# A change to a kernel

A Trainium2 kernel in raw Bass. Each change is traced through the code before it is run; then its result is given, and at the end why.

## The inputs

From the reference program:

~~~python
D_MODEL = 1024
BATCH = 1
SEQ = 512
DEPTH = 1
DEC_BATCH = 8
DEC_SEQ = 1
PAST_LEN = 2048
PAGE_SIZE = 128
EPS = 1e-6
POOL_WINDOWS = (2, 4, 8, 16)
N_POOL_GROUPS = len(POOL_WINDOWS)
D_POOL = D_MODEL
POOL_GROUP = D_POOL // N_POOL_GROUPS
POOL_HIST = max(POOL_WINDOWS) - 1
ATT_GROUPS = ((128, 1), (512, 4), (2048, 16))
N_ATT_GROUPS = len(ATT_GROUPS)
N_SLOTS = 8
HEAD_DIM = 64
N_HEADS = N_ATT_GROUPS * N_SLOTS
D_ATT = N_HEADS * HEAD_DIM
D_ATT_OUT = N_SLOTS * HEAD_DIM
D_FF = 2816
CONV_W = 3
D_IN = D_POOL + 3 * D_ATT + 2 * D_MODEL
IN_SPLITS = (D_POOL, D_POOL + D_ATT, D_POOL + 2 * D_ATT, D_POOL + 3 * D_ATT, D_POOL + 3 * D_ATT + D_MODEL)
kernel_name = 'hybrid_pool_dilated_attn_convffn_step'
_drawn_inputs = setup_inputs
def setup_inputs(seed: int = 0) -> dict:
    key = jax.random.key(seed)
    ks = jax.random.split(key, 28)
    f32 = jnp.float32
    def nrm(k, shape, s=1.0):
        return jax.random.normal(k, shape, f32) * s
    def gain(k):
        return 1.0 + nrm(k, (DEPTH, D_MODEL), 0.05)
    L = [min(win, PAST_LEN) for win, _ in ATT_GROUPS]
    return {
        'x_prompt': nrm(ks[0], (BATCH, SEQ, D_MODEL)),
        'x_sample': nrm(ks[1], (DEC_BATCH, DEC_SEQ, D_MODEL)),
        'c_prompt': nrm(ks[2], (BATCH, D_MODEL)),
        'c_sample': nrm(ks[3], (DEC_BATCH, D_MODEL)),
        'cache_k_w128': nrm(ks[4], (DEPTH, DEC_BATCH, L[0], N_SLOTS, HEAD_DIM)),
        'cache_v_w128': nrm(ks[5], (DEPTH, DEC_BATCH, L[0], N_SLOTS, HEAD_DIM)),
        'cache_k_w512': nrm(ks[6], (DEPTH, DEC_BATCH, L[1], N_SLOTS, HEAD_DIM)),
        'cache_v_w512': nrm(ks[7], (DEPTH, DEC_BATCH, L[1], N_SLOTS, HEAD_DIM)),
        'cache_k_w2048': nrm(ks[8], (DEPTH, DEC_BATCH, L[2], N_SLOTS, HEAD_DIM)),
        'cache_v_w2048': nrm(ks[9], (DEPTH, DEC_BATCH, L[2], N_SLOTS, HEAD_DIM)),
        'state_pool': nrm(ks[10], (DEPTH, DEC_BATCH, POOL_HIST, D_POOL)),
        'state_conv': nrm(ks[11], (DEPTH, DEC_BATCH, CONV_W - 1, 2 * D_FF)),
        'w_ada': nrm(ks[12], (DEPTH, D_MODEL, 6 * D_MODEL), 0.5 * D_MODEL ** -0.5),
        'b_ada': nrm(ks[13], (DEPTH, 6 * D_MODEL), 0.01),
        'g_pre_mix': gain(ks[14]),
        'g_post_mix': gain(ks[15]),
        'g_pre_ffn': gain(ks[16]),
        'g_post_ffn': gain(ks[17]),
        'w_in': nrm(ks[18], (DEPTH, D_MODEL, D_IN), D_MODEL ** -0.5),
        'w_pool_map': nrm(ks[19], (DEPTH, N_POOL_GROUPS, POOL_GROUP, POOL_GROUP), POOL_GROUP ** -0.5),
        'pool_scale': 1.0 + nrm(ks[20], (DEPTH, D_POOL), 0.1),
        'w_proj_pool': nrm(ks[21], (DEPTH, D_POOL, D_MODEL), D_POOL ** -0.5),
        'w_proj_att': nrm(ks[22], (DEPTH, D_ATT_OUT, D_MODEL), D_ATT_OUT ** -0.5),
        'w_out': nrm(ks[23], (DEPTH, D_MODEL, D_MODEL), D_MODEL ** -0.5),
        'w_up': nrm(ks[24], (DEPTH, D_MODEL, 2 * D_FF), D_MODEL ** -0.5),
        'w_conv': nrm(ks[25], (DEPTH, CONV_W, 2 * D_FF), CONV_W ** -0.5),
        'b_conv': nrm(ks[26], (DEPTH, 2 * D_FF), 0.01),
        'w_down': nrm(ks[27], (DEPTH, D_FF, D_MODEL), D_FF ** -0.5),
    }
def setup_inputs(seed=0):
    import zlib
    import numpy as np
    out = dict(_drawn_inputs(seed))
    spreads = {}
    factors = {'b_ada': 3.604, 'g_post_mix': 4.027, 'g_post_ffn': 4.133, 'b_conv': 8.0}
    for name, (base, spread) in spreads.items():
        noise = np.random.default_rng([zlib.crc32(name.encode()), seed]).standard_normal(out[name].shape)
        drawn = base * np.exp(spread * noise) if base else spread * noise
        out[name] = jnp.asarray(drawn.astype(out[name].dtype))
    for name, factor in factors.items():
        out[name] = (out[name] * factor).astype(out[name].dtype)
    return out
~~~

## The kernel

This version passes the check below. Parts that the changes do not touch are left out, as marked.

~~~python
from contextlib import ExitStack
import concourse.bass as bass
from concourse import mybir
F32 = mybir.dt.float32
F32R = mybir.dt.float32r
BF16 = mybir.dt.bfloat16
ALU = mybir.AluOpType
ACT = mybir.ActivationFunctionType
AX_X = mybir.AxisListType.X
P = 128
D = 1024
KT = D // P
TP = 512
NB = 8
TC = TP + NB
HALF = TC // 2
NS, HD = 8, 64
DA = NS * HD
DILS = (1, 4, 16)
NG = len(DILS)
WINS = tuple(P * d for d in DILS)
PAIRS = NS // 2
NR = 4
POOL_HIST = 15
FF = 2816
FT = FF // P
EPS = 1e-6
NEG = -1e30
BIG = 3e38
NADA = 6 * KT
MC = NB + 1
PROMPT = NB
BLK = 8
RAW = 4
UW = BLK * P
TAIL = POOL_HIST + NB
PRW = 32 - NS + NB * 32
CONV_TAIL = 2 + NB
NU = 15
STEPS = 8
TURN = [
# ... lines 42 to 47 left out
ADA = [(2 * j, 8 + 2 * j) for j in range(4)] + [(4 * c, 4 * c + 2) for c in range(4, 12)]
SADA = 8
OADA = SADA + PAIRS
FIRST, MIDDLE = SADA // 2, OADA // 2
LATE = 12 - MIDDLE
UNITS = (
# ... lines 54 to 57 left out
N = {u: n for n, u in enumerate(UNITS)}
MID = [("map", 0), ("map", 1)] + [("pp", q) for q in range(8)] + [("pa", q) for q in range(4)]
SUMS = (
# ... lines 61 to 64 left out
SUM = {s: i for i, s in enumerate(SUMS)}
PLACE = {0: 0, 1: 1, 2: 2}
for n in range(3, len(UNITS)):
    if UNITS[n] == ("up", 0, 1):
        PLACE[n] = 3
# ... lines 70 to 73 left out
LAST = {n: max(m for m in PLACE if m < n and PLACE[m] == PLACE[n]) for n in PLACE if any(PLACE[m] == PLACE[n] for m in PLACE if m < n)}
LAST_ROWS = [(0, slice(0, D // 2)), (0, slice(D // 2, D)), (1, slice(0, D)), (2, slice(0, D)), (3, slice(0, D // 2)), (3, slice(D // 2, D))]
SPLITS = sorted(PLACE)
SPLIT = {n: i for i, n in enumerate(SPLITS)}
def tiles(x):
    return x.rearrange("(k p) n -> p k n", p=P)
def unit_cols(n):
    return 6 * P if UNITS[n][0] == "down" and UNITS[n][2] == 2 else UW
def program(nc, ins, outs):
# ... lines 83 to 85 left out
    scratch = nc.dram_tensor("sample_qkv", (3 * NG, NB, DA), F32, kind="Internal").ap()
    with ExitStack() as ctx:
        def sem(name):
            return ctx.enter_context(nc.semaphore(name))
        def psum(name, shape):
            return ctx.enter_context(nc.psum_tensor(name, shape, F32))
        top = [2048]
        def region(nbytes):
            at = top[0]
            top[0] = at + (nbytes + 31) // 32 * 32
            assert top[0] <= 229344, top[0]
            return at
        def put(name, shape, dt, at):
            return nc.alloc_sbuf_tensor_at(name, [P, *shape], dt, offset=at)
        def new(name, shape, dt=F32):
            n = 2 if dt == BF16 else 4
            for s in shape:
                n *= s
            return put(name, shape, dt, region(n))
        FULL = KT * TC * 4
        r_act = region(2 * FULL)
# ... lines 107 to 114 left out
        w_lo = [new(f"w_lo{i}", [UW], F32R) for i in range(2)]
        r_ff = top[0]
        r_z = region(2 * FULL)
        thp, tha = put("thp", [KT, TC], F32, r_z), put("tha", [KT, TC], F32, r_z + FULL)
# ... lines 119 to 121 left out
        r_u = region(FULL)
        uT = put("uT", [KT, TC], F32, r_u)
        mix_hi, mix_lo = act_hi, act_lo
        mix_rows = put("mix_rows", [4, D], F32, r_u)
        r_att = region(9 * TC * 4)
        qkvT = put("qkvT", [9, TC], F32, r_att)
        r_o = region(2 * PAIRS * TC * 4)
        o_hi, o_lo = put("o_hi", [PAIRS, TC], F32R, r_o), put("o_lo", [PAIRS, TC], F32R, r_o + PAIRS * TC * 4)
        ada_rows = new("ada_rows", [4, P])
        r_ada = region(4 * UW * 4)
        vec_rows = put("vec_rows", [3, P], F32, r_ada)
        hist_rows = put("hist_rows", [D], F32, r_ada + 2048)
        AW = KT * 2 * P * 4
        r_more = top[0]
        vN = new("vN", [NG, 4, P])
        kN = new("kN", [2, 4, P])
        assert r_more + AW <= top[0]
        ada_raw = [put(f"ada_first{i}", [KT // 2, 4 * P], F32, at)
                   for i, at in enumerate((r_act, r_act + AW, r_o, r_o + AW, r_att, r_att + AW, r_more, r_ada + AW))]
        ada_raw += [put(f"ada_mid{i}", [KT // 2, 4 * P], F32, r_ada + AW * i) for i in range(2)]
        ada_raw += [put(f"ada_last{i}", [KT // 2, 4 * P], F32, at + AW * (i % 2)) for i, at in enumerate((r_att, r_att, r_o, r_o, r_z, r_z, r_z + FULL, r_z + FULL))]
        def ada_slot(s):
            return ada_raw[s if s < SADA else 2 if s == SADA else 8 + s % 2 if s < OADA else 10 + (s - OADA) % 8]
        r_s = top[0]
        w_hi.append(put("w_hi2", [UW], F32R, r_more))
        w_lo.append(put("w_lo2", [UW], F32R, r_more + UW * 4))
        w_hi.append(put("w_hi3", [UW], F32R, r_ada + 8192))
        w_lo.append(put("w_lo3", [UW], F32R, r_ada + 8192 + UW * 4))
        S = new("S", [2, 2, 256])
        PT = new("PT", [2, 512])
        oU = new("oU", [2, TP])
        mask = new("mask", [4, P], BF16)
        region(1600)
        x_sq = put("x_sq", [2, D], F32, r_s)
        sq, ssq = put("sq", [2, TC], F32, r_s), put("ssq", [TC], F32, r_s + 2 * TC * 4)
        mixb, un = put("mixb", [2, TC], F32, r_s + 3 * TC * 4), put("un", [4, TP], F32, r_s + 3 * TC * 4)
        x_new_sq = put("x_new_sq", [2, D], F32, r_s)
        r_pw = region(2 * (16 + TP) * 4)
        pw = put("pw", [2, 16 + TP], F32, r_pw)
        mod = new("mod", [NADA, MC])
        siluT = new("siluT", [KT * MC + 32 - MC])
        own_head, own_sample = new("own_head", [NS]), new("own_sample", [NB])
        vec = new("vec", [3 * 88])
        a_m, a_f, gg_m, gg_f = (new(n, [KT, MC]) for n in ("a_m", "a_f", "gg_m", "gg_f"))
        ident, ones = new("ident", [P]), new("ones", [1])
        smpT = new("smpT", [PAIRS, 9, NB])
        u_tail = new("u_tail", [KT, TAIL])
        hist_sum = new("hist_sum", [KT, NB])
        inv_count = new("inv_count", [16])
        eps = new("eps", [1])
        nrm, x_sum, xn_sum = new("nrm", [6, 4 + NB]), new("x_sum", [5]), new("xn_sum", [4])
        mixS, sSq, sSum = new("mixS", [KT, NB]), new("sSq", [KT, NB]), new("sSum", [NB])
        ind4 = new("ind4", [2, 4])
        near = new("near", [TP])
        stat = new("stat", [2, 2, 2, 4])
        picked, stat_t = new("picked", [16, 4]), new("stat_t", [4, 2, 2])
        gap, wgt, share = new("gap", [2, 2, 4]), new("wgt", [2, 2, 4]), new("share", [2, 2, 4])
        total, rtotal = new("total", [2, 4]), new("rtotal", [2, 4])
        small = new("small", [KT, NB])
        seed = new("seed", [14])
        slots = [put(f"cached{i}", [4, DA], F32, at)
                 for i, at in enumerate((r_ada, r_ada + 8192, r_att, r_att + 8192, r_u, r_u + 8192))]
        kS = [slots[i] for i in (0, 1, 2, 3, 0, 1)]
        qB = [put(f"qB{i}", [4, DA], F32, r_more + 8192 * i) for i in range(2)]
# ... lines 186 to 208 left out
        hu_tail = put("hu_tail", [2 * FT, CONV_TAIL], F32, r_pw)
        conv_rows = put("conv_rows", [2 * NB, P], F32, r_ada)
        cst = put("cst", [2, NB * 2 * FT], F32, r_ada + 8192)
        hu_rows = put("hu_rows", [CONV_TAIL, P], F32, r_cv)
        acc = [psum("acc0", [P, 2, 512]), psum("acc1", [P, 2, 512])]
        psS = psum("psS", [P, 1024])
        psT = psum("psT", [P, 1024])
        psA, psM, psE = psS[:, 256:384], psS[:, 768:896], psS[:, 928:992]
        psO = psT[:, 512:768]
        psA_first, psM_first = ([psS[:, at + P * i:at + P * (i + 1)] for i in range(2)] for at in (0, 512))
        psR = acc[0][:, 0, 400:400 + 4 + NB]
        psA_late = [psS[:, 512 * (c % 2):512 * (c % 2) + P] if c < LATE - 1 else psT[:, 512:512 + P] for c in range(LATE)]
        psM_late = [psT[:, P * (c % 2):P * (c % 2 + 1)] for c in range(LATE)]
        def sums_of(c):
            return psA_first[c % 2] if c < FIRST else psA if c < MIDDLE else psA_late[c - MIDDLE]
        def turned_of(c):
            x = psM_first[c % 2] if c < FIRST else psM if c < MIDDLE else psM_late[c - MIDDLE]
            return x.rearrange("p (a b c) -> p a b c", a=2, b=2)[:, :, :, 0:MC]
        def four_tiles(x, c):
            lo, hi = ADA[c]
            return x[:, lo:lo + 2 * (hi - lo)].rearrange("p (a b) -> p a b", a=2)[:, :, 0:2]
        accv = [a[:, :, 0:HALF] for a in acc]
        psX, psN = psT[:, 512:1024], [psS[:, 512:1024], psT[:, 0:512]]
        rs_p, rs_s1 = psT[:, 0:TP], psT[:, TP:TP + NB]
        rs_s = nrm[:, 5, 4:].unsqueeze(1).to_broadcast([P, KT, NB])
        def halves(x):
            return x.rearrange("p (a b) -> p a b", a=2)
        def by_class(x):
            return x.rearrange("p (r a i) -> p a i r", r=NR, a=2)
        def in_time(x):
            return x.rearrange("p a (i r) -> p a i r", r=NR)
        def blk(x, i):
            return x[:, i * P:(i + 1) * P]
        def cls(x, r):
            return x[:, r * (TC // NR):r * (TC // NR) + P]
# ... lines 244 to 287 left out
        hu_turned, hu_rowed, y_turned, ys_turned, y_ready, ys_ready, y_out = (
            sem(x) for x in ("hu_turned", "hu_rowed", "y_turned", "ys_turned", "y_ready", "ys_ready", "y_out"))
        silu_zeroed, copy_done, rows_done = sem("silu_zeroed"), sem("copy_done"), sem("rows_done")
        block = ctx.enter_context(nc.Block())
        def done(eng, u):
            eng.wait_ge(unit_done, N[u] + 1)
        def evacuated(eng, s):
            eng.wait_ge(acc_free[SUM[s] % 2], SUM[s] // 2 + 1)
        @block.sync
        def _(sp):
            def unit(u, src):
                n = N[u]
                if n >= RAW and n - RAW in SPLIT:
                    sp.wait_ge(lo_ready, SPLIT[n - RAW] + 1)
                elif n >= RAW:
                    sp.wait_ge(unit_done, n - RAW + 1)
                sp.dma_start(raw[:, n % RAW, 0:unit_cols(n)].rearrange("p (k n) -> p k n", n=src.shape[-1]), src).then_inc(raw_full[n % RAW], 16)
            def block_of(w, at, cols=P):
                return tiles(w)[:, :, at:at + cols]
            def ada_load(s):
# ... lines 308 to 333 left out
            def shifted(g, kv):
                j, n = ((4, 1016), (16, 1022), (89, 736))[g]
                a = caches[g][kv][0].rearrange("b l s d -> b (l s d)")[:, DA:]
                o = outs["new"][g][kv][1][0].rearrange("b l s d -> b (l s d)")[:, 0:(WINS[g] - 1) * DA]
                return tuple(x.rearrange("b (e j n) -> b e j n", e=16, n=n) for x in (o, a)), j
            def copy(g, j):
                for kv in range(2):
                    (o, a), _ = shifted(g, kv)
                    sp.dma_start(o[:, :, j:j + 1, :], a[:, :, j:j + 1, :]).then_inc(copy_done, 16)
            def rows_of(p, g, kv):
                o = outs["new"][g][kv][0][0, 0].rearrange("t s d -> t (s d)")[:, (p + PAIRS) * P - DA:(p + PAIRS + 1) * P - DA]
                return o.rearrange("(i r) c -> i r c", r=NR) if g else o
            def store_v(p, g):
                sp.wait_ge(v_nat, p * NG + g + 1)
                sp.dma_start(rows_of(p, g, 1), vN[:, g, :, :] if g else vN[:, 0, 3, :]).then_inc(v_out[g], 16)
            def store_k(p, g):
                i = p * NG + g
                sp.wait_ge(k_nat, i + 1)
                sp.dma_start(rows_of(p, g, 0), kN[:, i % 2, :, :] if g else kN[:, i % 2, 0, :]).then_inc(k_out[i % 2], 16)
# ... lines 353 to 357 left out
            rows = lambda x: x.rearrange("a (m c) -> (a m) c", c=P)
            sp.dma_start(vec_rows[0:48, 0, :], rows(ins["b_ada"])).then_inc(vec_loaded, 16)
            for i, n in enumerate(("g_pre_mix", "g_post_mix", "g_pre_ffn", "g_post_ffn", "pool_scale")):
                sp.dma_start(vec_rows[48 + 8 * i:56 + 8 * i, 0, :], rows(ins[n])).then_inc(vec_loaded, 16)
            wc = rows(ins["w_conv"][0])
            sp.dma_start(vec_rows[0:88, 1, :], wc[0:88, :]).then_inc(vec_loaded, 16)
            sp.dma_start(vec_rows[0:44, 2, :], wc[88:132, :]).then_inc(vec_loaded, 16)
            sp.dma_start(vec_rows[44:88, 2, :], rows(ins["b_conv"])).then_inc(vec_loaded, 16)
            def pair_unit(n):
                _, p, k = UNITS[n]
                if k < 9:
                    g, part = divmod(k, 3)
                    at = p * P + (D + part * NG * DA + g * DA)
                elif k < 11:
                    at = p * 2 * P + (k - 9) * P
                else:
                    at = p * 2 * P + (D + 3 * NG * DA + (k - 11) // 2 * D + (k - 11) % 2 * P)
                unit(UNITS[n], block_of(w_in, at))
# ... lines 376 to 382 left out
            def cached(i, kv):
                g, h = divmod(i, 2)
                return caches[g][kv][0, 4 * h:4 * h + 4].rearrange("b (i e) s d -> i b e (s d)", e=DILS[g])[:, :, 0, :]
            def load_k(i):
                if i < 2:
                    sp.wait_ge(ada_done, OADA - 1 + i)
                if i == 2:
                    done(sp, ("map", 0, 0))
                if i >= 4:
                    sp.wait_ge(score_sum, i - 3)
                sp.dma_start(kS[i][:, :, :], cached(i, 0)).then_inc(kS_full[i % 4], 16)
            def load_v(i):
                if i < 2:
                    sp.wait_ge(prod_done, i + 3)
                else:
                    sp.wait_ge(score_sum, i + 1)
                sp.dma_start(vS[i][:, :, :], cached(i, 1)).then_inc(vS_full, 16)
# ... lines 400 to 436 left out
            def proj_pool(i):
                unit(("pp", i, 0), block_of(ins["w_proj_pool"][0], i * P))
            def proj_att(i):
                unit(("pa", i, 0), tiles(ins["w_proj_att"][0])[:, :, i * 2 * P:(i + 1) * 2 * P])
# ... lines 441 to 529 left out
            sp.dma_start(outs["y"][1].rearrange("b t n -> (b t) n"), ys_rows[0:NB, :]).then_inc(y_out, 16)
            sp.wait_ge(y_out, 16 * (len(LAST_ROWS) + 1))
            sp.wait_ge(rows_done, 16 * (2 + CONV_TAIL))
            sp.wait_ge(new_rows, 16 * 2 * NG)
# ... lines 534 to 542 left out
            def step(ins_):
                n[0] += 1
                ins_.then_inc(pool_step, 1)
                pool.wait_ge(pool_step, n[0])
# ... lines 547 to 607 left out
        def _(act):
            def split(n):
                if n not in SPLIT:
                    return
                act.wait_ge(raw_full[n % RAW], 16 * (n // RAW + 1))
                if n in LAST:
                    act.wait_ge(unit_done, LAST[n] + 1)
                if n == 2:
                    act.wait_ge(ada_done, SADA - 1)
                act.activation(w_hi[PLACE[n]][:, 0:unit_cols(n)], raw[:, n % RAW, 0:unit_cols(n)], ACT.Copy).then_inc(hi_ready, 1)
            def free(s):
                return acc_free[SUM[s] % 2]
            def of(s):
                return accv[SUM[s] % 2]
# ... lines 622 to 630 left out
            act.wait_ge(xs_turned, 1)
            act.activation(xsT[:, :, :], acc[0][:, 1, 256:256 + KT * NB].rearrange("p (a b) -> p a b", a=KT), ACT.Copy).then_inc(xs_out, 1)
            act.wait_ge(vec_turned, 1)
            act.activation(vec[:, :], acc[1][:, 1, 0:3 * 88], ACT.Copy).then_inc(vec_out, 1)
            def root(n):
                c = slice(0, 5 if n == 1 else 4 + NB)
                act.wait_ge(mean_ready, n)
                act.activation(nrm[:, 1, c], nrm[:, 0, c], ACT.Sqrt).then_inc(std_ready, 1)
# ... lines 639 to 651 left out
            def turned_weights(p, j):
                t = p * STEPS + j
                act.wait_ge(turned, t + 1)
                if t >= 2:
                    act.wait_ge(valued, t // 2)
                src, dst = (x.rearrange("p (h c n) -> p h c n", h=2, c=2)[:, :, 1 if j == 0 else 0:2, :] for x in (psT[:, 0:512], PT[:, t % 2, :]))
                act.activation(dst, src, ACT.Copy).then_inc(copied, 1)
            def exps(p, i):
                for j in (2 * i, 2 * i + 1):
                    t, lo = p * STEPS + j, P if j == 0 else 0
                    for h in range(2):
                        act.wait_ge(maxed, 2 * t + h + 1)
                        act.activation(S[:, t % 2, h, lo:], S[:, t % 2, h, lo:], ACT.Exp, bias=stat[:, j // 4, 0, h, j % 4:j % 4 + 1], scale=-1.0,
                                       accum_out=stat[:, j // 4, 1, h, j % 4:j % 4 + 1]).then_inc(expd, 1)
            def weights(p):
                act.wait_ge(gap_ready, p + 1)
                act.activation(wgt[:, :, :, :], gap[:, :, :, :], ACT.Exp).then_inc(wgt_ready, 1)
            def joined(p):
                act.wait_ge(o_joined, p + 1)
                act.activation(o_hi[:, p, 0:TP], oU[:, 0, :], ACT.Copy).then_inc(o_hid, 1)
# ... lines 672 to 730 left out
                def merged_hi(i):
                    act.wait_ge(merged, i + 1)
                    act.activation(act_hi[:, i, :], tha[:, i, :], ACT.Copy).then_inc(act_ready, 1)
# ... lines 734 to 749 left out
            def late_evac(c):
                act.wait_ge(ada_done, OADA + 2 * c + 2)
                act.wait_ge(folded, MIDDLE + c - 1)
                act.activation(ada_rows[:, c % 4, :], sums_of(MIDDLE + c), ACT.Copy).then_inc(ada_rowed, 1)
            def taken(s, m, n, gg, b, scale):
                if m >= 2:
                    act.wait_ge(ssqd, 7 * (n // 8) + m - 1)
                act.activation(halves(sq[:, m % 2, :]), of(s), ACT.Square, scale=scale).then_inc(squared, 1)
                if m >= 2:
                    act.wait_ge(mix_turned, n - 1)
                act.activation(halves(b[:, m % 2, :]), of(s), ACT.Identity, scale=gg[:, m, PROMPT:MC]).then_inc(mix_out, 1)
            def last_rows(n, dst):
                act.wait_ge(mix_turned, n)
                act.activation(dst[:, :, 7 * P:], psX.rearrange("p (a b) -> p a b", a=4), ACT.Copy).then_inc(rows_out, 1)
# ... lines 764 to 855 left out
        def _(dve):
            n = [0]
            def mark(ins_):
                n[0] += 1
                ins_.then_inc(dve_step, 1)
                return n[0]
            def mine():
                dve.wait_ge(dve_step, n[0])
            def split(n):
                if n not in SPLIT:
                    return
                dve.wait_ge(hi_ready, SPLIT[n] + 1)
                cols = unit_cols(n)
                if n in LAST:
                    dve.wait_ge(unit_done, LAST[n] + 1)
                dve.tensor_tensor(w_lo[PLACE[n]][:, 0:cols], raw[:, n % RAW, 0:cols], w_hi[PLACE[n]][:, 0:cols].bitcast(F32), ALU.subtract).then_inc(lo_ready, 1)
            def free(s):
                return acc_free[SUM[s] % 2]
            def of(s):
                return accv[SUM[s] % 2]
            def ada_evac(c):
                dve.wait_ge(ada_done, 2 * c + 2)
                if c >= 2:
                    dve.wait_ge(folded, c - 1)
                dve.tensor_copy(ada_rows[:, c % 4, :], sums_of(c)).then_inc(ada_rowed, 1)
            def modulation(c):
                dve.wait_ge(folded, c + 1)
                lo, hi = ADA[c]
                dst = mod[:, lo:lo + 2 * (hi - lo), :].rearrange("p (a b) m -> p a b m", a=2)[:, :, 0:2, :]
                dve.tensor_tensor(dst, turned_of(c), four_tiles(vec, c).unsqueeze(3).to_broadcast([P, 2, 2, MC]), ALU.add).then_inc(ada_out, 1)
            def gains(dst, k0, nk, scale0, g0, plus):
                v = vec[:, g0 + k0:g0 + k0 + nk].unsqueeze(2).to_broadcast([P, nk, MC])
                return dve.scalar_tensor_tensor(dst[:, k0:k0 + nk, :], mod[:, scale0 + k0:scale0 + k0 + nk, :], plus, v, ALU.add, ALU.mult)
            dve.memset(siluT[:, KT * MC:], 0.0).then_inc(silu_zeroed, 1)
            dve.wait_ge(c_tanhed, 1)
            dve.scalar_tensor_tensor(c_silu[0:MC, :], c_tanh[0:MC, :], 1.0, c_rows[0:MC, :], ALU.add, ALU.mult).then_inc(c_ready, 1)
            dve.wait_ge(pool_k, 1)
            bs, b2 = slice(0, NB * NS), slice(NB * NS, P)
            for r in (bs, b2):
                dve.tensor_reduce(own_head[r, :], ident[r, r].rearrange("p (b h) -> p h b", h=NS), AX_X, ALU.add)
                ins_ = dve.tensor_reduce(own_sample[r, :], ident[r, r].rearrange("p (b h) -> p b h", h=NS), AX_X, ALU.add)
            ins_.then_inc(masks_ready, 1)
            mark(dve.tensor_reduce(ind4[:, 0, :], ident[:, :].rearrange("p (a b) -> p b a", b=4), AX_X, ALU.add))
            mine()
            mark(dve.tensor_scalar(ind4[:, 1, :], ind4[:, 0, :], -NEG, NEG, ALU.mult, ALU.add))
            mine()
            mark(dve.tensor_copy(near[:, :].rearrange("p (i r) -> p i r", r=NR), ident[:, :].unsqueeze(2).to_broadcast([P, P, NR])))
            dve.wait_ge(pool_k, 2)
            m3 = mask[:, 3, :].rearrange("p (a b) -> p a b", b=4)
            mark(dve.tensor_tensor(m3, m3, ind4[:, 1, :].unsqueeze(1).to_broadcast([P, 32, 4]), ALU.add))
            mark(dve.memset(x_sum[:, :], 1.0))
            mine()
            for t in range(4):
                dve.wait_ge(x_loaded[t], 16)
                if t >= 2:
                    dve.wait_ge(x_summed, t - 1)
                dve.tensor_tensor_reduce(x_sq[:, t % 2, :], x_rows[:, t, :], x_rows[:, t, :], 1.0, 0.0, ALU.mult, ALU.add,
                                         x_sum[:, t:t + 1]).then_inc(x_summed, 1)
            dve.wait_ge(xs_loaded, 16)
            dve.wait_ge(x_summed, 3)
            dve.tensor_tensor_reduce(x_sq[0:NB, 0, :], xs_rows[0:NB, :], xs_rows[0:NB, :], 1.0, 0.0, ALU.mult, ALU.add, x_sum[0:NB, 4:5]).then_inc(x_summed, 1)
            def inverse_root(n):
                c = slice(0, 5 if n == 1 else 4 + NB)
                v, r0, h, r1 = nrm[:, 0, c], nrm[:, 2, c], nrm[:, 3, c], nrm[:, 5, c]
# ... lines 920 to 941 left out
            def lo_of(u, k, base):
                dve.wait_ge(act_ready, base + k + 1)
                mine()
                dve.tensor_tensor(act_lo[:, k, 0:TP], u, act_hi[:, k, 0:TP].bitcast(F32), ALU.subtract).then_inc(act_split, 1)
            def normed(k):
                dve.tensor_tensor(uT[:, k, 0:TP], xT[:, k, :], rs_p, ALU.mult).then_inc(xr_ready, 1)
            def modulated(k):
                dve.wait_ge(xr_ready, k + 1)
                mark(dve.tensor_scalar(xT[:, k, :], uT[:, k, 0:TP], a_m[:, k, PROMPT:MC], mod[:, k, PROMPT:MC], ALU.mult, ALU.add))
# ... lines 951 to 983 left out
            def sum_hist():
                dve.wait_ge(hist_turned, 1)
                for gi in range(4):
                    win = 2 ** (gi + 1)
                    at = gi // 2 * 512 + gi % 2 * 240
                    src = psT[:, at:at + 240].rearrange("p (k b t) -> p k b t", k=2, b=NB)[:, :, :, 16 - win:]
                    ins_ = dve.tensor_reduce(hist_sum[:, 2 * gi:2 * gi + 2, :], src, AX_X, ALU.add)
                ins_.then_inc(hist_ready, 1)
            def scored_steps(p, i):
                dve.wait_ge(scored, p * STEPS // 2 + i + 1)
                if p or i:
                    dve.wait_ge(turned, p * STEPS + 2 * i)
                dve.memset(seed[:, 11:12], 0.0)
                for j in (2 * i, 2 * i + 1):
                    t, lo = p * STEPS + j, P if j == 0 else 0
                    m = mask[:, 2 * (j // 4):2 * (j // 4) + 2, :].rearrange("p a b -> p (a b)")
                    for h in range(2):
                        at = 512 * h + 256 * (j % 2)
                        dve.tensor_tensor_reduce(S[:, t % 2, h, lo:], psS[:, at + lo:at + 256], m[:, lo:], -1.0, BIG, ALU.add, ALU.min,
                                                 stat[:, j // 4, 0, h, j % 4:j % 4 + 1]).then_inc(maxed, 1)
            def take_values(p, i):
                dve.wait_ge(valued, p * STEPS // 2 + i + 1)
                dve.tensor_copy(oU[:, i // 2, 2 * P * (i % 2):2 * P * (i % 2) + 2 * P], psO).then_inc(o_taken, 1)
# ... lines 1007 to 1027 left out
            def join(p):
                in_order = lambda x: x.rearrange("p (r i) -> p i r", r=NR)
                timed = lambda x: x.rearrange("p (i r) -> p i r", r=NR)
                dve.wait_ge(share_spread, p + 1)
                dve.wait_ge(o_taken, (p + 1) * STEPS // 2)
                mark(dve.tensor_tensor(oU[:, 0, :], oU[:, 0, :], psT[:, 0:TP], ALU.mult))
                mark(dve.tensor_tensor(in_order(oU[:, 1, :]), in_order(oU[:, 1, :]), timed(psT[:, TP:2 * TP]), ALU.mult))
                mine()
                dve.tensor_tensor(timed(oU[:, 0, :]), timed(oU[:, 0, :]), in_order(oU[:, 1, :]), ALU.add).then_inc(o_joined, 1)
                dve.wait_ge(o_hid, p + 1)
                dve.tensor_tensor(o_lo[:, p, 0:TP], oU[:, 0, :], o_hi[:, p, 0:TP].bitcast(F32), ALU.subtract).then_inc(o_lod, 1)
# ... lines 1039 to 1080 left out
            def sample_scores(i):
                g, h = divmod(i, 2)
                dve.wait_ge(prod_done, i + 1)
                if i == 0:
                    dve.wait_ge(o_lod, PAIRS)
                src = kS[i][:, :, :].rearrange("p b (s d) -> p b s d", d=HD)
                dve.tensor_reduce(sall[:, g, 4 * h:4 * h + 4, :], src, AX_X, ALU.add).then_inc(score_sum, 1)
# ... lines 1088 to 1112 left out
            def merge_lo(i):
                dve.wait_ge(act_ready, 8 + i + 1)
                dve.tensor_tensor(act_lo[:, i, :], tha[:, i, :], act_hi[:, i, :].bitcast(F32), ALU.subtract).then_inc(merged_split, 1)
# ... lines 1116 to 1177 left out
            def sample_conv():
                dve.wait_ge(conv_turned, 1)
                for j in range(2):
                    src = psS[:, 512 * j:512 * j + NB * 2 * FT].rearrange("p (b m) -> p b m", b=NB)
                    w = vec[:, 88 + 44 * j:132 + 44 * j].unsqueeze(1).to_broadcast([P, NB, 2 * FT])
                    dve.tensor_tensor(cst[:, j, :].rearrange("p (b m) -> p b m", b=NB), src, w, ALU.mult).then_inc(conv_used, 1)
                dve.wait_ge(conv_used, 2)
                dve.tensor_tensor(hsc[:, :, :].rearrange("p b m -> p (b m)"), cst[:, 0, :], cst[:, 1, :], ALU.add).then_inc(hsc_ready, 1)
            def add_square(n, base, m):
                if m == 7:
                    return
                dve.wait_ge(squared, n + 1)
                if m:
                    dve.wait_ge(ssqd, base + m)
                dve.tensor_tensor(ssq[:, :], ssq[:, :], sq[:, m % 2, :], ALU.add).then_inc(ssqd, 1)
            def take_samples(s, n, gg):
                m = n % 8
                dve.wait_ge(mix_out, n + 1)
                dve.tensor_tensor(mixS[:, m, :], of(s)[:, 1, HALF - NB:], gg[:, m, 0:NB], ALU.mult).then_inc(free(s), 1)
            def rows(n, dst):
                m = n % 8
                dve.wait_ge(mix_turned, n + 1)
                dve.tensor_copy(dst[:, :, m * P:(m + 1) * P], psX.rearrange("p (a b) -> p a b", a=4)).then_inc(rows_out, 1)
            def update_samples():
                mark(dve.tensor_tensor(small[:, :, :], mixS[:, :, :], rs_s, ALU.mult))
                mine()
                return dve.tensor_tensor(xsT[:, :, :], xsT[:, :, :], small[:, :, :], ALU.add)
# ... lines 1205 to 1236 left out
            def scaled(t, k0, nk):
                c = slice(k0 * P, (k0 + nk) * P)
                dve.tensor_scalar(mix_rows[:, t, c], x_rows[:, t, c], nrm[:, 5, t:t + 1], None, ALU.mult).then_inc(xn_dve, 1)
# ... lines 1240 to 1252 left out
            def normed_odd(k):
                dve.wait_ge(xn_turned, k + 1)
                if k >= 4:
                    dve.wait_ge(act_split, 8 + k - 3)
                dve.tensor_scalar(un[:, k % 4, :], psN[1], a_f[:, k, PROMPT:MC], mod[:, 24 + k, PROMPT:MC], ALU.mult, ALU.add).then_inc(u_ready, 1)
# ... lines 1258 to 1302 left out
            for m in range(8):
                for part in range(3):
                    split(N["down", m, part] + 2)
                    if m and part == 0:
                        rows(8 + m - 1, ffn_rows)
                add_square(8 + m, 7, m)
                take_samples(("down", m), 8 + m, gg_f)
# ... lines 1310 to 1317 left out
        def _(pe):
            def blocks(s, slot, pairs, hi, lo, first=True, last=True):
                b = SUM[s] % 2
                for i, (blk_, t) in enumerate(pairs):
                    wh, wl = blk(w_hi[slot], blk_), blk(w_lo[slot], blk_)
                    for j, (w, x) in enumerate(((wh, hi), (wh, lo), (wl, hi))):
                        for half in range(2):
                            ins_ = pe.matmul(acc[b][:, half, 0:HALF], w, x[:, t, half * HALF:(half + 1) * HALF],
                                             start=first and i == 0 and j == 0, stop=last and i == len(pairs) - 1 and j == 2)
                return ins_
            def one_half(s, slot, pairs, hi, lo, half):
                c = slice(half * HALF, (half + 1) * HALF)
                for i, (blk_, t) in enumerate(pairs):
                    wh, wl = blk(w_hi[slot], blk_), blk(w_lo[slot], blk_)
                    for j, (w, x) in enumerate(((wh, hi), (wh, lo), (wl, hi))):
                        ins_ = pe.matmul(acc[SUM[s] % 2][:, half, 0:HALF], w, x[:, t, c], start=i == 0 and j == 0, stop=i == len(pairs) - 1 and j == 2)
                return ins_
            def ready(u):
                pe.wait_ge(lo_ready, SPLIT[N[u]] + 1)
                return PLACE[N[u]]
            def take(s):
                if SUM[s] >= 2:
                    pe.wait_ge(acc_free[SUM[s] % 2], SUM[s] // 2)
            put_in = {"scores": 0, "adas": 0, "folds": 0, "stats": 0}
            def first_bank_read():
                if put_in["scores"]:
                    pe.wait_ge(maxed, put_in["scores"])
                if put_in["adas"]:
                    pe.wait_ge(ada_rowed, put_in["adas"])
            def second_bank_read():
                if put_in["scores"]:
                    pe.wait_ge(maxed, put_in["scores"])
                if put_in["folds"]:
                    pe.wait_ge(ada_out, put_in["folds"])
                if put_in["stats"]:
                    pe.wait_ge(gap_ready, put_in["stats"])
            def ada(s):
                c = s // 2
                pe.wait_ge(ada_in[s % 8], 16 * (s // 8 + 2))
                if s % 2 == 0 and FIRST <= c < MIDDLE:
                    first_bank_read()
                if s % 2 == 0 and 2 <= c < FIRST:
                    pe.wait_ge(ada_rowed, c - 1)
                for i in range(KT // 2):
                    k = s % 2 * 4 + i
                    for j in range(4):
                        ins_ = pe.matmul(sums_of(c)[32 * j:32 * j + 32, :], siluT[:, MC * k:MC * k + 32], ada_slot(s)[:, i, j * P:(j + 1) * P],
                                         start=k == 0, stop=k == KT - 1)
                ins_.then_inc(ada_done, 1)
                put_in["adas"] = c + 1
            def fold(c):
                pe.wait_ge(ada_rowed, c + 1)
                if c >= FIRST:
                    second_bank_read()
                elif c >= 2:
                    pe.wait_ge(ada_out, c - 1)
                pe.transpose(psM_first[c % 2] if c < FIRST else psM, ada_rows[:, c % 4, :], ident[:, :]).then_inc(folded, 1)
                put_in["folds"] = c + 1
            pe.wait_ge(pool_k, 1)
            pe.wait_ge(c_ready, 1)
            for k in range(KT):
                ins_ = pe.transpose(acc[1][:, 0, k * MC:(k + 1) * MC], c_silu[0:MC, k * P:(k + 1) * P], ident[0:MC, 0:MC])
            ins_.then_inc(silu_turned, 1)
            def sums(x, first, last):
                for j in range(4):
                    pe.matmul(psR[:, j:j + 1], blk(x, j), ones[:, :], start=first and j == 0, stop=False)
                return pe.matmul(psR[:, 4:], ones[:, :].to_broadcast([P, P]), x[:, TP:TC], start=False, stop=last)
            def turn(n, b):
                pe.wait_ge(mix_out, n + 1)
                if n:
                    pe.wait_ge(rows_out, n)
                for t in range(4):
                    ins_ = pe.transpose(blk(psX, t), blk(b[:, n % 2, :], t), ident[:, :])
                ins_.then_inc(mix_turned, 1)
            def hi_pass(units, slots_, t, first, base, hidden):
                pe.wait_ge(act_ready, base + t + 1)
                pe.wait_ge(us_hid, hidden)
                for s, slot in zip(units, slots_):
                    for i, w in enumerate((w_hi, w_lo)):
                        for half in range(2):
                            pe.matmul(acc[SUM[s] % 2][:, half, 0:HALF], blk(w[slot], t), act_hi[:, t, half * HALF:(half + 1) * HALF],
                                      start=first and i == 0, stop=False)
            def lo_pass(units, slots_, t, last, base):
                pe.wait_ge(act_split, base + t + 1)
                for s, slot in zip(units, slots_):
                    for half in range(2):
                        ins_ = pe.matmul(acc[SUM[s] % 2][:, half, 0:HALF], blk(w_hi[slot], t), act_lo[:, t, half * HALF:(half + 1) * HALF],
                                         start=False, stop=last)
                    if last:
                        ins_.then_inc(unit_done, 1)
            def busy(n):
                for _ in range(n):
                    pe.transpose(acc[1][:, 0, 0:P], ident[:, :], ident[:, :])
            def spread():
                pe.wait_ge(rooted, 1)
                for j in range(5):
                    ins_ = pe.transpose(psT[:, j * P:(j + 1) * P], nrm[:, 5, j:j + 1].to_broadcast([P, P]), ident[:, :])
                ins_.then_inc(rs_ready, 1)
            for i in range(8):
                t, k0 = i // 2, i % 2 * 4
                if i % 2 == 0:
                    pe.wait_ge(x_loaded[t], 16)
                if i >= 2:
                    pe.wait_ge(x_out, i - 1)
                for k in range(4):
                    at = 512 * (i % 2) + k * P
                    ins_ = pe.transpose(psT[:, at:at + P], x_rows[:, t, (k0 + k) * P:(k0 + k + 1) * P], ident[:, :])
                ins_.then_inc(x_turned, 1)
            pe.wait_ge(xs_loaded, 16)
            for k in range(KT):
                ins_ = pe.transpose(acc[0][:, 1, 256 + k * NB:256 + (k + 1) * NB], xs_rows[0:NB, k * P:(k + 1) * P], ident[0:NB, 0:NB])
            ins_.then_inc(xs_turned, 1)
            pe.wait_ge(vec_loaded, 16 * 9)
            for i in range(3):
                ins_ = pe.transpose(acc[1][:, 1, 88 * i:88 * i + 88], vec_rows[0:88, i, :], ident[0:88, 0:88])
            ins_.then_inc(vec_turned, 1)
            pe.wait_ge(silu_out, 1)
            pe.wait_ge(silu_zeroed, 1)
            busy(13)
            ada(0)
            busy(14)
            ada(1)
            pe.wait_ge(x_out, 8)
            spread()
            fold(0)
            busy(30)
            ada(2)
            busy(18)
            ada(3)
            def first_units(t):
                if t == 0:
                    pe.wait_ge(xs_out, 1)
                    pe.wait_ge(vec_out, 1)
                two, slots_ = [("pair", 0, k) for k in range(2)], [ready(("pair", 0, k)) for k in range(2)]
                hi_pass(two, slots_, t, t == 0, 0, t // 2 + 1)
                lo_pass(two, slots_, t, t == KT - 1, 0)
            for j in range(1, 4):
                first_units(2 * j - 2)
                fold(j)
                first_units(2 * j - 1)
                if j < 3:
                    ada(2 * j + 2)
                    ada(2 * j + 3)
            first_units(6)
            first_units(7)
            def turn_hist():
                pe.wait_ge(hist_loaded, 16)
                for k in range(KT):
                    at = (k % 4) * NB * POOL_HIST + 512 * (k // 4)
                    ins_ = pe.transpose(psT[:, at:at + NB * POOL_HIST], hist_rows[0:NB * POOL_HIST, k * P:(k + 1) * P],
                                        ident[0:NB * POOL_HIST, 0:NB * POOL_HIST])
                ins_.then_inc(hist_turned, 1)
            def scores(p, i):
                if i == 0:
                    evacuated(pe, ("pair", p, 0))
                    evacuated(pe, ("pair", p, 1))
                if i == 2:
                    evacuated(pe, ("pair", p, 6))
# ... lines 1476 to 1478 left out
                for j in (2 * i, 2 * i + 1):
                    for c in range(1 if j < 4 else 2):
                        for h in range(2):
                            rows = slice(64 * h, 64 * h + 64)
                            at = 512 * h + 256 * (j % 2)
                            if j == 0:
                                ins_ = pe.matmul(psS[:, at + P:at + 2 * P], blk(qkvT[rows, 0, :], 0), blk(qkvT[rows, 1, :], 0), start=True, stop=True)
                            elif j < 4:
                                ins_ = pe.matmul(psS[:, at:at + 2 * P], blk(qkvT[rows, 0, :], j), qkvT[rows, 1, (j - 1) * P:(j + 1) * P], start=True, stop=True)
                            else:
                                ins_ = pe.matmul(psS[:, at + c * P:at + (c + 1) * P], cls(qkvT[rows, 3 + 3 * c, :], j - 4), cls(qkvT[rows, 4 + 3 * c, :], j - 4),
                                                 start=True, stop=True)
                put_in["scores"] = 2 * (p * STEPS + 2 * i + 2)
                ins_.then_inc(scored, 1)
            def values(p, i):
                pe.wait_ge(copied, p * STEPS + 2 * i + 2)
                pe.wait_ge(v_nat, p * NG + (1, 2, 3, 3)[i])
                pe.wait_ge(k_nat, p * NG + (1, 1, 1, 3)[i])
                if p or i:
                    pe.wait_ge(o_taken, p * STEPS // 2 + i)
                for j in (2 * i, 2 * i + 1):
# ... lines 1500 to 1506 left out
            def turn_weights(p, j):
                t = p * STEPS + j
                pe.wait_ge(expd, 2 * t + 2)
                if t:
                    pe.wait_ge(copied, t)
                if j == 0 and p:
                    pe.wait_ge(o_lod, p)
                for h in range(2):
                    for c in range(1 if j == 0 else 0, 2):
                        ins_ = pe.transpose(blk(psT[:, 0:512], 2 * h + c), blk(S[:, t % 2, h, :], c), ident[:, :])
                ins_.then_inc(turned, 1)
            def turn_kv(p, k, which, done_):
                pe.wait_ge(hist_ready, 1)
                if p:
                    pe.wait_ge(o_lod, p)
                for r in range(4):
                    src = cls(qkvT[:, which, :], r) if k else blk(qkvT[:, which, :], r)
                    if k == 0 and which == 1:
                        if r:
                            continue
                        src = blk(qkvT[:, which, :], 3)
                    ins_ = pe.transpose(psT[:, 512 + r * P:512 + (r + 1) * P], src, ident[:, :])
                ins_.then_inc(done_, 1)
            def move_stat(p):
                pe.wait_ge(expd, 2 * STEPS * (p + 1))
                second_bank_read()
                put_in["stats"] = p + 1
                for b in range(4):
                    ins_ = pe.matmul(psE[:, 16 * b:16 * b + 16], blk(near[:, :], b), stat[:, 1, :, :, :].rearrange("p s h r -> p (s h r)"), start=True, stop=True)
                ins_.then_inc(stat_moved, 1)
            def spread_shares(p):
# ... lines 1538 to 1542 left out
                for g in range(2):
                    for b in range(4):
                        for h in range(2):
                            at = 512 * g + b * P
                            ins_ = pe.matmul(psT[64 * h:64 * h + 64, at:at + P], share[:, g, h, b:b + 1].to_broadcast([P, 64]), ident[:, :],
                                             start=True, stop=True)
                ins_.then_inc(share_spread, 1)
            for p in range(PAIRS):
                for what, k in TURN:
                    s = ("pair", p, k)
                    if what == "unit":
                        if p or k >= 2:
                            slot = ready(s)
                            take(s)
# ... lines 1557 to 1559 left out
                    elif what == "v":
                        evacuated(pe, ("pair", p, 3 * k + 2))
                        if p or k:
                            pe.wait_ge(v_nat, p * NG + k)
                            pe.wait_ge(k_nat, p * NG + (1 if k else 0))
                            pe.wait_ge(o_taken, p * STEPS // 2 + k)
                        turn_kv(p, k, 3 * k + 2, v_turned)
                    elif what == "k":
                        evacuated(pe, ("pair", p, 3 * k + 1))
                        pe.wait_ge(v_nat, p * NG + (3 if k else 1))
                        if p or k:
                            pe.wait_ge(k_nat, p * NG + k)
                            pe.wait_ge(o_taken, p * STEPS // 2 + (3 if k else 0))
# ... lines 1573 to 1601 left out
            def sample_in():
                pe.wait_ge(score_sum, 6)
                pe.wait_ge(tail_ready, 1)
                for g in range(NG):
                    ins_ = pe.transpose(psT[0:NB * NS, 512 + g * P:512 + (g + 1) * P], sall[:, g, :, :].rearrange("p a b -> p (a b)"), ident[:, :])
                ins_.then_inc(smp_in, 1)
            def sample_turn():
                pe.wait_ge(o_new_ready, 1)
                for g in range(NG):
                    ins_ = pe.transpose(psT[:, g * NB * NS:(g + 1) * NB * NS], sc[0:NB * NS, g * P:(g + 1) * P], ident[0:NB * NS, 0:NB * NS])
                ins_.then_inc(smp_turned, 1)
            def sample_values():
                pe.wait_ge(pr_ready, 1)
                pe.wait_ge(vS_full, 96)
                for g in range(NG):
                    for j in range(4):
                        for h in range(2):
                            rows = slice(64 * (j % 2) + 32 * h, 64 * (j % 2) + 32 * h + 32)
                            at = 32 - NS + 32 * (4 * h + j) - NS * j
                            ins_ = pe.matmul(psT[rows, 512:1024], prT[:, g, at:at + 32], vS[2 * g + h][:, j, :],
                                             start=g == 0 and j < 2, stop=g == NG - 1 and j >= 2)
                ins_.then_inc(pv_done, 1)
            def sample_out():
                pe.wait_ge(masks_ready, 1)
                pe.wait_ge(o_rowed, 1)
                for p in range(PAIRS):
                    ins_ = pe.matmul(psT[:, p * NB:(p + 1) * NB], o_rows[:, 2 * p:2 * p + 2, :].rearrange("p a b -> p (a b)"),
                                     own_sample[:, :], start=True, stop=True)
                ins_.then_inc(smp_summed, 1)
            for pos, (what, m) in enumerate(MID):
# ... lines 1632 to 1644 left out
                if what == "pp":
# ... lines 1646 to 1651 left out
                    if m == 7:
                        sample_turn()
                    blocks(("pp", m), slot, [(i, i) for i in range(KT // 2, KT)], mix_hi, mix_lo, first=False).then_inc(unit_done, 1)
                    if m == 1:
                        pe.wait_ge(o_lod, PAIRS)
# ... lines 1657 to 1687 left out
            def late_ada(s):
                c = (s - OADA) // 2
                if s % 2 == 0 and c == 0:
                    pe.wait_ge(conv_used, 2)
                if s % 2 == 0 and 2 <= c < LATE - 1:
                    pe.wait_ge(ada_rowed, MIDDLE + c - 1)
                if s % 2 == 0 and c == LATE - 1:
                    pe.wait_ge(rows_out, 8)
                ada(s)
            def late_couple(c):
                late_ada(OADA + 2 * c)
                late_ada(OADA + 2 * c + 1)
            def late_fold(c):
                pe.wait_ge(ada_rowed, MIDDLE + c + 1)
                if c:
                    pe.wait_ge(ada_out, MIDDLE + c)
                pe.transpose(psM_late[c], ada_rows[:, c % 4, :], ident[:, :]).then_inc(folded, 1)
            for m in range(2, 8):
                slot = ready(("out", m, 0))
# ... lines 1707 to 1712 left out
                if m == 7:
                    late_fold(1)
                blocks(("out", m), slot, [(6, 6), (7, 7)], act_hi, act_lo, first=False).then_inc(unit_done, 1)
                if m == 3:
                    pe.wait_ge(conv_loaded, 16)
# ... lines 1718 to 1730 left out
            pe.wait_ge(squared, 8)
            sums(sq[:, 1, :], False, True).then_inc(summed, 1)
            turn(7, mixb)
            late_couple(2)
# ... lines 1735 to 1738 left out
            pe.wait_ge(xs_new_summed, 1)
            pe.matmul(psR[:, 4:], ones[:, :].to_broadcast([P, P]), sSum[:, :], start=True, stop=True).then_inc(summed, 1)
            late_ada(OADA + 9)
            late_fold(3)
# ... lines 1743 to 1808 left out
            pe.wait_ge(squared, 16)
            sums(sq[:, 1, :], False, True).then_inc(summed, 1)
            turn(15, ffnb)
            pe.wait_ge(hu_rowed, 2)
# ... lines 1813 to 1816 left out
def kernel(**inputs):
# ... lines 1818 to 1822 left out
    for name, a in inputs.items():
        a = np.ascontiguousarray(a)
        arrays[f"in_{name}"] = a
        ins[name] = nc.dram_tensor(f"in_{name}", a.shape, mybir.dt.from_np(a.dtype), kind="ExternalInput").ap()
    names = []
    def out(name, *shape):
        names.append(f"out_{name}")
        return nc.dram_tensor(f"out_{name}", shape, F32, kind="ExternalOutput").ap()
# ... lines 1831 to 1839 left out
~~~

## The check

Each version is built for the chip and then run in the instruction-level simulator with its race detector on. The run must end, and the outputs must be finite and agree with the reference within bounds. A version can fail by a data race, a semaphore race, a deadlock, NaN or inf, wrong values, a read of memory that it has not written, or a refusal by the build. The simulator fills memory that was never written with NaN and refuses most reads of bytes that still belong to an earlier tile.

## Change 1, to the kernel above

~~~diff
--- before.py
+++ after.py
@@ -149,6 +149,8 @@
         w_lo.append(put("w_lo3", [UW], F32R, r_ada + 8192 + UW * 4))
         S = new("S", [2, 2, 256])
         PT = new("PT", [2, 512])
+        warm = put("warm", [2, 512], F32R, top[0])
+        warm_half = put("warm_half", [2, 1024], BF16, top[0])
         oU = new("oU", [2, TP])
         mask = new("mask", [4, P], BF16)
         region(1600)
@@ -886,6 +888,7 @@
             def gains(dst, k0, nk, scale0, g0, plus):
                 v = vec[:, g0 + k0:g0 + k0 + nk].unsqueeze(2).to_broadcast([P, nk, MC])
                 return dve.scalar_tensor_tensor(dst[:, k0:k0 + nk, :], mod[:, scale0 + k0:scale0 + k0 + nk, :], plus, v, ALU.add, ALU.mult)
+            dve.memset(warm[:, :, :].bitcast(F32), 0.0).then_inc(silu_zeroed, 1)
             dve.memset(siluT[:, KT * MC:], 0.0).then_inc(silu_zeroed, 1)
             dve.wait_ge(c_tanhed, 1)
             dve.scalar_tensor_tensor(c_silu[0:MC, :], c_tanh[0:MC, :], 1.0, c_rows[0:MC, :], ALU.add, ALU.mult).then_inc(c_ready, 1)
@@ -1405,9 +1408,11 @@
                                          start=False, stop=last)
                     if last:
                         ins_.then_inc(unit_done, 1)
-            def busy(n):
-                for _ in range(n):
-                    pe.transpose(acc[1][:, 0, 0:P], ident[:, :], ident[:, :])
+            def busy(moving, n, rows=P, cols=P, start=True):
+                for i in range(n):
+                    out = acc[1][0:cols, 0, 0:moving.shape[-1]] if len(moving.shape) == 2 else acc[1][0:cols, :, 0:moving.shape[-1]]
+                    w = warm_half if moving.dtype == BF16 else warm
+                    pe.matmul(out, w[0:rows, 0, P * (i % 2):P * (i % 2) + cols], moving, start=start or i == 0, stop=start or i == n - 1)
             def spread():
                 pe.wait_ge(rooted, 1)
                 for j in range(5):
@@ -1432,17 +1437,24 @@
                 ins_ = pe.transpose(acc[1][:, 1, 88 * i:88 * i + 88], vec_rows[0:88, i, :], ident[0:88, 0:88])
             ins_.then_inc(vec_turned, 1)
             pe.wait_ge(silu_out, 1)
-            pe.wait_ge(silu_zeroed, 1)
-            busy(13)
+            pe.wait_ge(silu_zeroed, 2)
+            busy(warm_half[:, 1, 0:260], 6)
+            busy(warm[:, 1, 0:260], 6)
             ada(0)
-            busy(14)
+            busy(warm[:, 1, 0:512].rearrange("p (a b) -> p a b", b=2)[:, :, 0], 6)
+            busy(warm[:, 1, 1:261], 6)
             ada(1)
             pe.wait_ge(x_out, 8)
             spread()
             fold(0)
-            busy(30)
+            busy(warm[0:64, 1, 0:260], 7, rows=64)
+            busy(warm[:, 1, 0:260], 7, cols=64)
+            busy(warm[:, 1, 0:260], 8, start=False)
+            busy(warm_half[:, 1, 0:512], 5)
             ada(2)
-            busy(18)
+            busy(warm[:, 1, 0:320], 6)
+            busy(warm[0:32, 1, 0:512], 4, rows=32)
+            busy(warm[:, :, 0:130], 6)
             ada(3)
             def first_units(t):
                 if t == 0:
~~~

### Trace

1. The diff, hunk by hunk.
   - Hunk 1 puts `warm` ([2,512] F32R) and `warm_half` ([2,1024] BF16) at `top[0]`, just before `oU = new(...)`. It touches SBUF bytes only.
   - Hunk 2 adds a DVE memset of `warm` through `bitcast(F32)`, with a second increment of `silu_zeroed`.
   - Hunk 3 replaces the transposes in `busy` by matmuls with zero operands. They write `acc[1]`, either one bank or `acc[1][..., :, 0:n]`.
   - Hunk 4 raises the wait on `silu_zeroed` to 2. It makes ten `busy` calls with moving operands of 256, 260, 320 and 512 columns and one of [P, 2, 130].

2. Space and overlap. `put` does not advance `top[0]`, so the next `new` gives `oU` the same start. `warm` is 2*512*4 = 4096 bytes and `warm_half` is 2*1024*2 = 4096 bytes. `oU` is 2*512*4 = 4096 bytes. All three cover one range, r_s+8192 to r_s+12288, since S and PT take 4096 each. No total grows. `x_sq`, which DVE writes early, is 2*1024*4 = 8192 bytes from r_s and ends exactly where `warm` begins. `sq`/`ssq` end at r_s+6240. `mixb` (to 10400) and `un` (to 14432) do overlap `warm`, but they belong to the norm phases far later. `ada_first6` at r_more ends 2048 bytes below r_s. Some placements (lines 186 to 208) are left out, so a hidden early tenant cannot be excluded.

3. Is `oU` written while PE still reads `warm`? The first printed write is `take_values(0, 0)`, behind `dve.wait_ge(valued, 1)`. `valued` comes from the PE work of `values`, issued after every `busy`. The Trainium skill's TensorE page states that matmuls start and end in program order, so that count implies the warm reads are over. The overlay is ordered.

4. Is `warm` written before it is read? DVE memsets all 1024 words, then the tail of siluT, and each memset increments `silu_zeroed`. PE runs `pe.wait_ge(silu_zeroed, 2)` before the first `busy`. The value 2 needs both increments, both from DVE, so neither can stand in for another. The bytes under `warm_half` are the same zeroed bytes, and a zero fp32 word is two zero bf16 values. The reads reach `warm_half[:, 1, 0:512]`, bytes 2048 to 3072, and its weights use columns 0:256. The highest index of `warm[:, 1, ...]` is 511. All lie inside.

5. Operand types. In each call `w` follows the dtype of `moving`: BF16 with BF16, F32R with F32R. Weights are `P*(i%2)` to `P*(i%2)+cols`, at most column 256 of 512. K agrees: 64 with `rows=64`, 32 with `rows=32`, otherwise 128. The stepped operand has 256 columns at a step of 2. The slice `1:261` starts 4 bytes in, a multiple of its element size. One question stays open: the memset writes `warm` as F32, while the kernel's other printed F32R matmul operands are written through F32R outputs. The Trainium skill does not say whether a producer must write F32R, so this carries some risk and no verdict.

6. One-bank outputs. For 2-D moving operands the output is `acc[1][0:cols, 0, 0:n]`. n = 512 is 2048 bytes, exactly one bank; 260 is 1040 bytes; 320 is 1280 bytes. `acc[1]` bank 0 held the c transposes in columns 0 to 71, and `pe.wait_ge(silu_out, 1)` precedes the first `busy`. ACT's read of `vec` is in bank 1 of `acc[1]`, a different bank. So these calls collide with nothing printed.

7. Accumulation flags. With the default `start=True`, each matmul starts and stops its own group. With `start=False`, n = 8: i=0 has start True, i=1..6 have both False, and i=7 has stop True. Everything adds zeros. Later real users of `acc[1]` begin with `start=first and i == 0` in `hi_pass`, which clears the bank's bits and overwrites. No zero leaks into a sum. The calls with 32 or 64 rows use row group 0 upwards and share rows with their full-height neighbours, so they are not disjoint row tiles running together.

8. The last call, `busy(warm[:, :, 0:130], 6)`. The moving shape is [128, 2, 130], length 3, so `out = acc[1][0:128, :, 0:130]`. `acc[1]` is `[P, 2, 512]` of F32, whose row is 4096 bytes. The first block of 130 columns covers bytes 0 to 519 and the second covers 2048 to 2567. Banks are 2048 bytes, so the first block is in one bank and the second in the next. This is one instruction with 260 output columns in two banks. The total is under 512, so the column limit does not catch it. The bank limit is separate.

9. May one matmul write two banks? The Trainium skill's PSUM page says a single matmul instruction can only target one bank on this chip, and that its zero region is the one bank holding the output's start address. Every other printed matmul keeps its output in one bank: `blocks`, `hi_pass` and `lo_pass` fix `half` per instruction, and `psT[rows, 512:1024]` is a single bank. Nothing in `busy` splits the third axis. The operand is thus outside the hardware rule on all six trips, fixed by shapes alone at build time.

10. Is there also a race in that second bank? Columns 0:130 of `acc[1]` bank 1 hold transposed `vec_rows`, which ACT reads with `act.wait_ge(vec_turned, 1)`. `pe.wait_ge(vec_out, 1)` stands only in `first_units(0)`, after this call. An indirect path may cover it: `spread()` waits for `rooted`, which follows DVE's root work. That needs `std_ready` from an ACT Sqrt defined after the `vec` copy on a strict FIFO queue. Part of `inverse_root` is left out, so the chain cannot be completed from print. It probably orders the read.

11. Removed waits. The old `busy` had no waits, and its read of `ident` was covered by `pool_k`. The new matmuls read only `warm` and `warm_half`, so nothing guarded by `pool_k` moves. `ada(0)` to `ada(3)` keep their own waits. The count of 2 on `silu_zeroed` is reachable because the memsets precede `dve.wait_ge(c_tanhed, 1)`, so no cycle forms.

12. Weighing. The overlay on `oU`, the zero fill, the count of 2 and the flags all close. The fault met first is the [128, 2, 130] output spread over two PSUM banks by one matmul. It does not depend on a schedule and would be met when the kernel is built. The F32 producer for F32R operands is a second possible refusal. The bank 1 read of `vec` is a weaker race suspicion that only comes up if the build accepts the instruction. The forecast is a refusal by the build. The remaining chance of a pass is that the builder takes a two-bank output, in which case only zeros are written.

Verdict before the run: the build refuses it (chance of passing: 23 in 100).

### Result

The version read memory that it had not written, or went out of bounds.

~~~text
RuntimeError: Attempt to read data for sbuf tensor warm_half_103 (id: 60) accessed memory that's potentially conflicting with
  - warm_102 (line 99, 
~~~

## Trying a fix

The message, cut after "line 99, ", says that a read through `warm_half` meets bytes belonging to `warm`. Both `put` lines take `top[0]`, so their 4096 bytes coincide. DVE writes them only as `warm`; then `busy(warm_half[:, 1, 0:260], 6)` reads them as another tensor that nothing ever wrote. The `warm_half` placement set this off. `warm_half[:, 1, 0:512]` would fail alike. A repair must give `warm_half` its own bytes and its own counted fill. About 350 bytes likely remain below 229344, and `mask` follows `oU`, so both must share `oU`'s 4096. All operands are zero, so weights and moving columns may coincide: 512 words take 2048 bytes, 1024 halves another 2048. Step 9's two-bank output is mended too, by folding both blocks into bank 0.

~~~diff
--- before.py
+++ after.py
@@ -150,6 +150,6 @@
         S = new("S", [2, 2, 256])
         PT = new("PT", [2, 512])
-        warm = put("warm", [2, 512], F32R, top[0])
-        warm_half = put("warm_half", [2, 1024], BF16, top[0])
+        warm = put("warm", [512], F32R, top[0])
+        warm_half = put("warm_half", [1024], BF16, top[0] + 2048)
         oU = new("oU", [2, TP])
         mask = new("mask", [4, P], BF16)
@@ -889,5 +889,6 @@
                 v = vec[:, g0 + k0:g0 + k0 + nk].unsqueeze(2).to_broadcast([P, nk, MC])
                 return dve.scalar_tensor_tensor(dst[:, k0:k0 + nk, :], mod[:, scale0 + k0:scale0 + k0 + nk, :], plus, v, ALU.add, ALU.mult)
-            dve.memset(warm[:, :, :].bitcast(F32), 0.0).then_inc(silu_zeroed, 1)
+            dve.memset(warm[:, :].bitcast(F32), 0.0).then_inc(silu_zeroed, 1)
+            dve.memset(warm_half[:, :], 0.0).then_inc(silu_zeroed, 1)
             dve.memset(siluT[:, KT * MC:], 0.0).then_inc(silu_zeroed, 1)
             dve.wait_ge(c_tanhed, 1)
@@ -1411,7 +1412,7 @@
             def busy(moving, n, rows=P, cols=P, start=True):
                 for i in range(n):
-                    out = acc[1][0:cols, 0, 0:moving.shape[-1]] if len(moving.shape) == 2 else acc[1][0:cols, :, 0:moving.shape[-1]]
+                    out = acc[1][0:cols, 0, 0:moving.shape[-1]] if len(moving.shape) == 2 else acc[1][0:cols, 0, 0:2 * moving.shape[-1]].rearrange("p (a b) -> p a b", a=2)
                     w = warm_half if moving.dtype == BF16 else warm
-                    pe.matmul(out, w[0:rows, 0, P * (i % 2):P * (i % 2) + cols], moving, start=start or i == 0, stop=start or i == n - 1)
+                    pe.matmul(out, w[0:rows, P * (i % 2):P * (i % 2) + cols], moving, start=start or i == 0, stop=start or i == n - 1)
             def spread():
                 pe.wait_ge(rooted, 1)
@@ -1438,22 +1439,22 @@
             ins_.then_inc(vec_turned, 1)
             pe.wait_ge(silu_out, 1)
-            pe.wait_ge(silu_zeroed, 2)
-            busy(warm_half[:, 1, 0:260], 6)
-            busy(warm[:, 1, 0:260], 6)
+            pe.wait_ge(silu_zeroed, 3)
+            busy(warm_half[:, 0:260], 6)
+            busy(warm[:, 0:260], 6)
             ada(0)
-            busy(warm[:, 1, 0:512].rearrange("p (a b) -> p a b", b=2)[:, :, 0], 6)
-            busy(warm[:, 1, 1:261], 6)
+            busy(warm[:, 0:512].rearrange("p (a b) -> p a b", b=2)[:, :, 0], 6)
+            busy(warm[:, 1:261], 6)
             ada(1)
             pe.wait_ge(x_out, 8)
             spread()
             fold(0)
-            busy(warm[0:64, 1, 0:260], 7, rows=64)
-            busy(warm[:, 1, 0:260], 7, cols=64)
-            busy(warm[:, 1, 0:260], 8, start=False)
-            busy(warm_half[:, 1, 0:512], 5)
+            busy(warm[0:64, 0:260], 7, rows=64)
+            busy(warm[:, 0:260], 7, cols=64)
+            busy(warm[:, 0:260], 8, start=False)
+            busy(warm_half[:, 0:512], 5)
             ada(2)
-            busy(warm[:, 1, 0:320], 6)
-            busy(warm[0:32, 1, 0:512], 4, rows=32)
-            busy(warm[:, :, 0:130], 6)
+            busy(warm[:, 0:320], 6)
+            busy(warm[0:32, 0:512], 4, rows=32)
+            busy(warm[:, 0:260].rearrange("p (a b) -> p a b", a=2), 6)
             ada(3)
             def first_units(t):
~~~

Each tensor now owns 2048 bytes, is filled by its own memset, and PE waits for all three increments before the first read. Together they end where `oU` ends, so no space total moves. All outputs stay in bank 0 of `acc[1]`, away from the transposed vectors. Risks left are the stepped and odd-start F32R operands, a left-out tenant of `oU`'s bytes or another use of `silu_zeroed`. These look smaller than the faults closed. Chance of passing: 80 in 100.

The patched version passed the check.

The run confirms the separate ranges, the added memset and the wait for 3; it was not on a chip. For the reported fault the patch only quiets the check, since the same zeros are read with or without it; it keeps every call. The one-bank output was not tested alone. "both must share `oU`'s 4096" is not borne out: printed lines leave 2048 bytes free at `r_ada` + 6144 early, between `hist_rows` and `ada_first7`. "A repair must give `warm_half` its own bytes" is too strict as well: reading the halves through a cast view of `warm` would leave one name, but that was not tried. The 350 bytes rest on left-out lines.

## Why change 1 failed

The rule comes from the message, and the check applies it to most reads: when a tensor's bytes are read, they must last have been written under that tensor's own name. Before the change `busy` read only `ident`, one name behind `pool_k`. For this fault a chip would read zeros: the memset covers all 4096 bytes, a zero fp32 word is two zero bf16 values, and the semaphore orders write before read. Only the checker objects.

The trace in hindsight. Step 4 went wrong: "The bytes under `warm_half` are the same zeroed bytes". It is true of the bytes, but assumed that a write under one name serves a read under another. Step 2 had already found one range for all three tensors, yet step 3 asked only about `oU`'s timing. Listing the printed writers of `warm_half` gives none, and its first read follows at once; that showed the failure before the run.

Steps 8 and 9 correctly describe a two-bank output, and the PSUM page's rule stands. The patched version keeps those 260 columns in one bank, which also removes step 10's access to bank 1. Step 12 wrongly ranked it first. The report was a read conflict, raised in the run that follows the build. The build had therefore not refused the two-bank output, so step 12's "would be met when the kernel is built" and the verdict are false. What the simulator says of that matmul is not shown. Step 5's doubt about the F32 memset is no refusal: the patched version still fills `warm` through `bitcast(F32)`.

To carry over. When a change puts two names on the same SBUF bytes, look for a write under each name that is read, since this checker refuses most reads through a name whose bytes were last written under the other. Right bytes and right semaphore order do not close that question.
